# A change to a kernel

A Trainium2 kernel in raw Bass for eight cores. Each change is traced through the code before it is run; then its result is given, and at the end why.

## The inputs

From the reference program:

~~~python
D_MODEL = 1024
BATCH = 1
SEQ = 512
DEPTH = 1
GDN_HEADS = 4
GDN_DK = 64
GDN_DV = 64
GDN_CONV = 4
GDN_CHUNK = 64
MOBA_HEADS = 4
MOBA_HD = 64
MOBA_BLOCK = 256
MOBA_TOPK = 3
MOBA_QCHUNK = 32
MLA_HEADS = 4
MLA_Q_LORA = 192
MLA_KV_LORA = 128
MLA_NOPE = 64
MLA_ROPE = 32
MLA_V = 64
MLA_QBLOCK = 128
ROPE_THETA = 10000.0
S5_GROUP = 16
S5_GROUPS = 16
S5_WIDTH = S5_GROUP * S5_GROUPS
S5_STATE = 64
D_FF = 2816
FFN_CONV = 3
EPS = 1e-6
GDN_W = GDN_HEADS * GDN_DV
MOBA_W = MOBA_HEADS * MOBA_HD
MLA_W = MLA_HEADS * MLA_V
D_MIX = GDN_W + MOBA_W + MLA_W + S5_WIDTH
SPLITS = (GDN_HEADS * GDN_DK, GDN_HEADS * GDN_DK, GDN_W, GDN_W, GDN_HEADS, GDN_HEADS,
          MOBA_W, MOBA_W, MOBA_W,
          MLA_Q_LORA, MLA_KV_LORA, MLA_ROPE,
          S5_WIDTH)
N_IN = sum(SPLITS)
kernel_name = 'hymba_style_hybrid_trunk'
~~~

The reference program's inputs, by name, type and shape, before any split over the cores:

~~~text
x: float32 [1, 512, 1024]
norm1_g: float32 [1, 1024]
w_in: float32 [1, 1024, 2408]
gdn_conv_w: float32 [1, 4, 768]
gdn_a_log: float32 [1, 4]
gdn_dt_bias: float32 [1, 4]
gdn_norm_g: float32 [1, 64]
mla_q_norm_g: float32 [1, 192]
mla_w_uq: float32 [1, 192, 384]
mla_kv_norm_g: float32 [1, 128]
mla_w_ukv: float32 [1, 128, 512]
s5_lam_re: float32 [1, 16, 64]
s5_lam_im: float32 [1, 16, 64]
s5_b_re: float32 [1, 16, 64, 16]
s5_b_im: float32 [1, 16, 64, 16]
s5_c_re: float32 [1, 16, 16, 64]
s5_c_im: float32 [1, 16, 16, 64]
s5_d: float32 [1, 16, 16]
s5_log_dt: float32 [1, 16]
s5_glu_w: float32 [1, 256, 256]
s5_glu_b: float32 [1, 256]
w_out: float32 [1, 1024, 1024]
norm2_g: float32 [1, 1024]
ffn_w_up: float32 [1, 1024, 5632]
ffn_conv_w: float32 [1, 3, 5632]
ffn_w_down: float32 [1, 2816, 1024]
final_norm_g: float32 [1024]
~~~

## The kernel

This version passes the check below. Parts that the changes do not touch are left out, as marked.

~~~python
import math
from contextlib import ExitStack
import numpy as np
import concourse.bass as bass
from concourse import mybir
F32 = mybir.dt.float32
BF16 = mybir.dt.bfloat16
ALU = mybir.AluOpType
ACT = mybir.ActivationFunctionType
AX = mybir.AxisListType
CORES = 8
RING = 3
STRIP = 64
P = 128
L = 512
OWN = L // CORES
HALO = 2
WIN = OWN + HALO
W0 = L - WIN
PAD = WIN
D = 1024
KD = D // P
H = 4
HD = 64
PAIRS = H // 2
CH = 64
NCH = L // CH
QC = 2
QT = QC * CH
CONV = 4
QW = QT + CONV
LEVELS = 6
QLORA, KVLORA, ROPE, MLA_QK = 192, 128, 32, 96
G, GW, NS = 16, 16, 64
ST = G * NS // P
PROBS = 3
BLK = 4
DFF = 2816
JF = DFF // P
UPG = JF // 2
EPS = 1e-6
BIG = 1e30
ROUND = 1.5 * 2.0 ** 23
TWO_PI = (6.28125, 1.9350051879882812e-3, 3.0199159819567529e-7)
A_Q, A_K, A_V, A_Z, A_A, A_B, M_Q, M_K, M_V, C_Q, C_KV, C_KR, S_U = (
    0, 256, 512, 768, 1024, 1028, 1032, 1288, 1544, 1800, 1992, 2120, 2152)
MIX_ORDER = [0, 1, 6, 7, 2, 3, 4, 5]
WEAVE = """
m1.0.1 bt gkk.1 lt0 m2.0.1 lt1 uA:4 gkq.1 uA m1.0.2 lt2 gv.1 lt3 krope.0 uB:2 m2.0.2 uB:2 m1.1.0 uB:2
m1.0.3 uB:2 m1.1.1 z.0 su m2.0.3 m2.1.1 z.1 mk0:2 m1.0.4 horner.0 m1.1.2 mk0:2 m2.0.4 mk0:1 m2.1.2 mk0:2
m1.0.5 mk0:1 m1.1.3 cq m2.0.5 css m2.1.3 bu.0 yt.0 kvss m1.1.4 bu.1 zm:1 guw.0 zm:1 m2.1.4 zm:1 gpt.0 zm m1.1.5 scan.0 rec.0.0 mk1:2
m2.1.5 scan.1 rec.0.1 mk1:1 yt.1 scan.2 mk1:1 rec.0.2 mk1:1 cqn.0 guw.1 rec.0.3 mk1:1 rec.0.4 mk1:2 rec.0.5 mlaq gpt.1 y.0 rec.0.6 gelu.0 mlak0 rec.1.0
mlak1 rec.1.1 kcopy.0 glu.0 glu.1 mlavA gws.0 rec.1.2 mlavB gfin.0 rec.1.3 gout.0 score.0 rec.1.4 gfac.0
score.1 rec.1.5 gouT.0 score.2 diag.0 rec.1.6 out.2 gws.1 out.3 gfin.1 gout.1 gfac.1
pt.0 diag.1 score.3 out.0 pt.1 pv.0 gouT.1 diag.2 score.4 out.1 pt.2 pv.1 diag.3 score.5
pt.3 pv.2 diag.4 score.6 out.4 pt.4 pv.3 diag.5 score.7 out.5
pt.5 pv.4 diag.6 pt.6 pv.5 diag.7 pt.7 pv.6 out.6 pv.7 out.7
"""
CONSTS = [("ident", P), ("zeros", HALO), ("istack", CH), ("blockones", P), ("dmask", CH), ("level", LEVELS * CH),
          ("selbc", 2 * P), ("seltok", 16), ("scanmask", L), ("steps", P), ("ropec", L), ("ropes", L), ("bmask", 2),
          ("mask", L)]
CO, _at = {}, 0
for _n, _w in CONSTS:
    CO[_n] = _at
    _at += _w
CONST_COLS = _at
VECS = [("n1", KD), ("n2", KD), ("conv", CONV * 6), ("qn", 2), ("kvn", 1), ("glub", 2), ("sd", 2), ("gn", 1), ("lre", ST),
        ("lim", ST), ("ldt", ST), ("dtb", 1), ("alog", 1), ("sign", 1), ("taps", 3 * 2 * JF), ("b", 2 * ST * GW), ("c", 2 * ST * GW)]
VO, _at = {}, 0
for _n, _w in VECS:
    VO[_n] = _at
    _at += _w
VEC_COLS = _at
UNIT = 4 * D
IN_UNITS = 6
U_TOK, U_LATE = 2, 5
U_OUT0 = IN_UNITS
U_FFN0 = U_OUT0 + 2
DPU = 4
DOWNS = -(-JF // DPU)
FFN_ORDER = [("up", 0), ("up", 1)]
for _n in range(DOWNS):
    FFN_ORDER += [("up", _g) for _g in (2 * _n + 2, 2 * _n + 3) if _g < UPG] + [("down", _n)]
UNITS = U_FFN0 + len(FFN_ORDER)
WARM = 3
WUQ, WUKV, WGLU = 2 * D, 3 * D, 3 * D + 512
def constants(core):
    c = np.zeros((P, CONST_COLS), np.float32)
    def put(name, a):
        c[:a.shape[0], CO[name]:CO[name] + a.shape[1]] = a
    r = np.arange(P)
    j, i = r[:, None] % CH, np.arange(CH)[None, :]
    put("ident", np.eye(P, dtype=np.float32))
    put("istack", (j == i).astype(np.float32))
    put("blockones", (r[:, None] // HD == r[None, :] // HD).astype(np.float32))
    put("dmask", np.where(i >= j, 0.0, -BIG).astype(np.float32))
    for l in range(LEVELS):
        s = 1 << l
        m = (j > i) & (i // (2 * s) == j // (2 * s)) & (i // s != j // s)
        c[:, CO["level"] + CH * l:CO["level"] + CH * (l + 1)] = m
    for p in range(PAIRS):
        for a in range(2):
            h = 2 * p + a
            for base in (0, 32):
                c[base + h, CO["selbc"] + P * p + HD * a:CO["selbc"] + P * p + HD * (a + 1)] = 1.0
            for q in range(4):
                c[32 * q + h, CO["seltok"] + 8 * a + 2 * q + p] = 1.0
    put("scanmask", np.broadcast_to((np.arange(L) % CH != 0).astype(np.float32), (P, L)))
    put("steps", np.broadcast_to(np.arange(P, 0, -1).astype(np.float32), (P, P)))
    start = OWN * (core + 1) - L
    freq = np.float32(10000.0) ** (-np.arange(0, ROPE, 2, dtype=np.float32) / np.float32(ROPE))
    ang = np.maximum(np.arange(start, start + L), 0).astype(np.float32)[None, :] * freq.astype(np.float32)[:, None]
    cos, sin = np.cos(ang).astype(np.float32), np.sin(ang).astype(np.float32)
    put("ropec", np.tile(np.concatenate([cos, cos]), (4, 1)))
    put("ropes", np.tile(np.concatenate([-sin, sin]), (4, 1)))
    put("bmask", (r[:, None] // NS == np.arange(2)[None, :]).astype(np.float32))
    key, query = np.arange(L)[None, :], (W0 + np.arange(WIN))[:, None]
    real = (key + start >= 0) | (query + start < 0)
    put("mask", np.where((key <= query) & real, 0.0, -BIG).astype(np.float32))
    return c
def vectors(a):
    v = np.zeros((P, VEC_COLS), np.float32)
    def put(name, arr, row=0, col=0):
        v[row:row + arr.shape[0], VO[name] + col:VO[name] + col + arr.shape[1]] = arr
# ... lines 125 to 132 left out
    put("gn", np.tile(a["gdn_norm_g"][0][:, None], (2, 1)))
# ... lines 134 to 139 left out
    put("sign", -np.ones((H, 1), np.float32), row=96)
    put("taps", a["ffn_conv_w"][0].reshape(3 * 2 * JF, P).T)
    for r, name in enumerate(("s5_b_re", "s5_b_im")):
        b = a[name][0].reshape(ST, 2, NS, GW).transpose(1, 2, 0, 3).reshape(P, ST * GW)
        put("b", b, col=ST * GW * r)
    for r, name in enumerate(("s5_c_re", "s5_c_im")):
        b = a[name][0].reshape(ST, 2, GW, NS).transpose(1, 3, 0, 2).reshape(P, ST * GW)
        put("c", b, col=ST * GW * r)
    return v
def weight_units(a):
    w_in, u = a["w_in"][0], np.zeros((UNITS, P, UNIT), np.float32)
    def cols(at, n, width=P):
        t = np.zeros((KD, P, width), np.float32)
        t[:, :, :n] = w_in[:, at:at + n].reshape(KD, P, n)
        return t.transpose(1, 0, 2).reshape(P, KD * width)
# ... lines 155 to 161 left out
    both = np.concatenate([w_in[:, M_V:M_V + 256], w_in[:, S_U:S_U + 256]], 1)
    u[U_TOK] = both.reshape(KD, P, 512).transpose(1, 0, 2).reshape(P, UNIT)
    u[3] = np.concatenate(half(M_K) + half(S_U), 1)
    u[4] = np.concatenate(half(A_Z) + half(M_Q), 1)
# ... lines 166 to 175 left out
    for n in range(2):
        u[U_OUT0 + n] = out[4 * n:4 * n + 4].transpose(1, 0, 2).reshape(P, UNIT)
    up = a["ffn_w_up"][0].reshape(KD, P, 2, UPG, 256)
    up = up.transpose(3, 1, 0, 2, 4).reshape(UPG, P, UNIT)
    down = np.zeros((DPU * DOWNS, P, D), np.float32)
    down[:JF] = a["ffn_w_down"][0].reshape(JF, P, D)
    down = down.reshape(-1, DPU, P, D).transpose(0, 2, 1, 3).reshape(-1, P, UNIT)
    for i, (part, n) in enumerate(FFN_ORDER):
        u[U_FFN0 + i] = (up if part == "up" else down)[n]
    return u
_INS = ["x", "norm1_g", "w_in", "gdn_conv_w", "gdn_a_log", "gdn_dt_bias", "gdn_norm_g", "mla_q_norm_g",
# ... lines 187 to 189 left out
def hybrid_core(nc, a):
    ctx = ExitStack()
    with ctx:
        def sb(name, shape, dt=F32):
            return ctx.enter_context(nc.sbuf_tensor(name, shape, dt))
        def sem(name):
            return ctx.enter_context(nc.semaphore(name))
        def sems(name):
            return [sem(f"{name}{p}") for p in range(PAIRS)]
        const = sb("const", [P, CONST_COLS])
        vec = sb("vec", [P, VEC_COLS])
        ring = sb("ring", [P, RING, UNIT])
        hT = sb("hT", [P, KD, PAD + L])
        rstd = sb("rstd", [P, L])
# ... lines 204 to 217 left out
        GDN = 4 * 2 * L + 3 * L + 2 * 2 * QT
# ... lines 219 to 234 left out
        BC = 2 * ST * 2 * GW
# ... lines 236 to 256 left out
        conv = [magz[:].rearrange("p s t -> p (s t)")[:, 4 * OWN * b:4 * OWN * b + 4 * OWN].rearrange("p (m t) -> p m t", m=4)
                for b in range(2)]
        g_all = gkv[:].rearrange("p j t -> p (j t)")[:, 0:JF * OWN].rearrange("p (j t) -> p j t", j=JF)
        rstd_row = gate[:, 0, :]
        def frame(k, first=0, n=L):
            return hT[:, k, PAD + first:PAD + first + n]
        blocks_of, stack_of = [], []
        for p in range(PAIRS):
# ... lines 265 to 271 left out
            BLOCKED = at
# ... lines 273 to 280 left out
            s["vnew"] = gk[p][:, 2 * QT:3 * QT].rearrange("p (c v) -> p c v", c=QC)
            blocks_of.append(b)
            stack_of.append(s)
        k0_raw = stack_of[0]["U"].rearrange("p c i -> p (c i)")
        rA, rB = (mov[0:4].rearrange("p b n -> p (b n)")[:, L * n:L * n + L] for n in range(2))
        gate_arg, gate_log = (mov[0:100].rearrange("p b n -> p (b n)")[64:100, L * n:L * n + L] for n in range(2))
        rC, rD = (utok[0:4].rearrange("p b n -> p (b n)")[:, L * n:L * n + L] for n in range(2))
        squares = s5buf[:, 0:KD * L].rearrange("p (k t) -> p k t", k=KD)
        power = s5buf[:, 0:S5T].rearrange("p (r s t) -> p r s t", r=2, s=ST)
        tmp = s5buf[:, S5T:S5T + 4 * ST * WIN]
        prod = tmp.rearrange("p (m s t) -> p m s t", m=4, s=ST)
        zprod = tmp[:, 0:4 * L].rearrange("p (m s b c) -> p m s b c", m=4, s=ST // 2, b=BLK)
        rotated = s5buf[:, 0:2 * ST * WIN].rearrange("p (r n) -> p r n", r=2)
        apart = s5buf[:, 2 * ST * WIN:3 * ST * WIN].rearrange("p (f m t) -> p f m t", f=2, m=4)
        rot4 = rotated.rearrange("p r (s t) -> p r s t", s=ST)
        late = hT[:].rearrange("p k t -> p (k t)")
        k96 = late[0:MLA_QK, 0:H * L].rearrange("p (h t) -> p h t", h=H)
        mlav = late[:, H * L:H * L + D].rearrange("p (b n) -> p b n", b=BLK)
        prob = [late[0:WIN, H * L + D + L * b:H * L + D + L * b + L] for b in range(PROBS)]
        ropet = utok[:].rearrange("p b n -> p (b n)").rearrange("p (m t) -> p m t", m=2)
        x2T = utok[:].rearrange("p b n -> p (b n)")[:, 0:KD * WIN].rearrange("p (k t) -> p k t", k=KD)
        junk = mov[:].rearrange("p b n -> p (b n)")
        x2_squares = junk[:, 0:KD * WIN].rearrange("p (k t) -> p k t", k=KD)
        gain = rstd
        swapped = mix[0:32].rearrange("p k t -> p (k t)")[:, 0:L]
        y_sb = gkv[:].rearrange("p j t -> p (j t)")[:, JF * OWN:JF * OWN + L]
        slots = [[ring[:, r, :]] for r in range(RING)] + [[late[:, 0:UNIT]], [rot[:], s5w[:, 0:2 * D]]]
        slots += [[arena[:, UNIT * n:UNIT * n + UNIT]] for n in range(4)]
        S_FRAME, S_S5, S_GDN, S_S5BUF = RING, RING + 1, RING + 2, RING + 5
        FFN_SLOTS = [S_S5, S_S5BUF, U_LATE % RING, S_GDN, S_GDN + 1, S_GDN + 2, U_OUT0 % RING, S_FRAME,
                     (U_OUT0 + 1) % RING]
        ps = ctx.enter_context(nc.psum_tensor("ps", [P, 8 * L], F32))
        def bank(b, n=L, at=0):
            return ps[:, b * L + at:b * L + at + n]
        both_parts = ps[:, 4 * L:8 * L].rearrange("p (h q c a i) -> p h q c a i", h=2, q=PAIRS, c=NCH // 2, a=2)
        beta_k = utok[:].rearrange("p b n -> p (b n)").rearrange("p (c a i) -> p c a i", c=NCH, a=2)
        YT = ps[0:CH, 2 * L:4 * L].rearrange("p (c n) -> p c n", c=NCH)
        WB = ps[:, 2 * L:4 * L]
        s_x = [sem(f"frame_loaded{k}") for k in range(KD)]
        s_const, s_vec, s_win, s_gain, s_store = (sem(n) for n in (
            "constants_loaded", "vectors_loaded", "window_loaded", "gain_loaded", "stored"))
        slot_loaded = [sem(f"weights_loaded{s}") for s in range(RING + 6)]
        first_loaded = [sem(f"first_tile_loaded{m}") for m in range(3)]
        tile_done = sem("tile_in_psum")
        side_done, side_used = ({n: sem(f"{n}_{what}") for n in ("qss", "tok")} for what in ("in_psum", "used"))
        tile_used = [sem(f"tile_used{b}") for b in range(2)]
        act_step, dve_step, pool_step = sem("scalar_step"), sem("vector_step"), sem("pool_step")
        cleared, identity_set, blocks_clear, pad_clear, masks16 = (sem(n) for n in (
            "constants_set", "identity_set", "blocks_cleared", "pad_cleared", "bf16_masks_ready"))
        s_n1, sq_ready, sq_added, gained, raw_used, rms_ps, rstd_ready, h_ready, k0_conv = (sem(n) for n in (
            "gain1_loaded", "squares", "squares_added", "frame_times_gain", "unnormed_used", "square_sums", "rstd_ready",
            "h_ready", "k0_convolved"))
        conv0, silu_done, row_act, row_dve = (sem(n) for n in (
            "conv_first_tap", "silu_done", "rows_by_scalar", "rows_by_vector"))
        qsq, q_ready = sem("q_squares"), sem("q_normed")
        pre_ps, pre_act, pre_dve, late_ps, late_act, late_dve = (sems(n) for n in (
            "operands_in_psum", "operands_by_scalar", "operands_by_vector", "outputs_in_psum", "outputs_by_scalar",
            "outputs_by_vector"))
        K_NORMED, DECAY_ARG, BETA_K, LT_DONE, KW_KD_DONE, ATT_DONE, BETA_V = range(1, 8)
        K_SUMS, GAMMA, BETA, KK, KQ, V_TOKENS = range(1, 7)
        K_SQUARES, K_FACTOR, G_LAST, G_EXP, K_HALF, K_BLOCKS, DECAY = range(1, 8)
        U_W, W_T, TRANSITIONS, W_STATE, O_PS, O_T = range(1, 7)
        U_DONE, W_DONE, WT_DONE, PT_DONE, O_SQUARES, O_FACTOR = range(1, 7)
        V_NEW, O_SUMS, O_HALF, O_NORMED, MIXED = range(1, 6)
        GATE_LOGS, GAMMAS, LAST_LESS_GAMMA, BETA_DECAY = range(1, 5)
        qd_ready, vbd_ready, m1_ps, m1_ready, x_ready, yt_ps, invT_ready, m2_ps, kv_ps, state_ready = (sems(n) for n in (
            "qd_blocks", "v_blocks", "m1_ps", "m1_ready", "inverse", "inverse_transposed", "inverse_blocks", "m2_ps",
            "state_ps", "state_ready"))
        z_ready = sem("z_silu_ready")
        (s5_act, s5_dve, mag_ready, rot_ready, power_ready, bbd_ready, ct_ready, z_ps, z_used, zred_ready,
         bu_ps, rot_prod, rot_sum, apart_ready, unrot, xs_ready, y_ps, yd_ready, gelu_ready, glu_ps, glu_sig, s5mix,
         magz_ready, scanned) = (sem(n) for n in (
            "s5_by_scalar", "s5_by_vector", "decay_powers", "rotations", "powers", "b_blocks", "c_blocks",
            "block_states_ps", "block_states_used", "block_states", "bu_ps", "rotated_products",
            "rotated_sums", "inputs_apart", "unrotated_products", "states_ready", "y_ps", "y_plus_d", "gelu", "glu_ps",
            "glu_gate", "s5_mixed", "scan_decay", "states_scanned"))
        (cq_fac, kv_fac, cq_ready, kv_ready, q_copied, krot, kcopy) = (
            sem(n) for n in ("cq_factor", "ckv_factor", "cq_normed", "ckv_normed", "mla_q_copied", "rope_key",
                             "rope_key_copied"))
        sc_ps, sc_max, p_exp, diag_ready, pT_ps, pT_ready, pv_done, attmix = (sem(n) for n in (
            "scores", "scores_max", "prob_exp", "norm_diagonal", "prob_transposed", "probT_ready", "pv_done",
            "attention_mixed"))
        out_done, x2_ready, x2_sq, h2_ready = (sem(n) for n in ("out_product", "x2_ready", "x2_squares", "h2_ready"))
        up_done, up_scaled, up_tap, up_mid, up_conv, up_silu, g_ready, row_ps, row_ready, down_done = (
            sem(n) for n in ("up_in_psum", "up_scaled", "up_first_tap", "up_second_tap", "up_conv_done", "up_silu", "g_ready",
                             "norm_row_ps", "norm_row_ready", "down_done"))
        x3_sq, x3_sum, x3_fac, y_ready = (sem(n) for n in ("x3_squares", "x3_sums", "x3_factor", "out_ready"))
        def C(name, w=None, lo=0, hi=P, off=0):
            return const[lo:hi, CO[name] + off:CO[name] + off + (w or dict(CONSTS)[name])]
        def V(name, col=0, n=1, lo=0, hi=P):
            return vec[lo:hi, VO[name] + col:VO[name] + col + n]
        ident, istack = C("ident"), C("istack")
        S = lambda k: s5p[:, k, :]
        def blocks(t, c):
            return t[:, c].rearrange("p a i -> p (a i)")
        def flat(t):
            return t.rearrange("p c i -> p (c i)")
        def half(t, e):
            return t[HD * e:HD * e + HD]
        def ps3(b, n=NCH, at=0):
            return bank(b, n * CH, at).rearrange("p (c i) -> p c i", c=n)
        PARTS = {n: 8 for n in ("misc", "k0", "v0", "k1", "v1", "ckv", "mk0", "mk1", "mvA", "mvB", "uA", "uB")}
        PARTS.update(q=2, su=2, zm=4, cq=2)
        SUB = {"misc": (0, 0), "k0": (0, 1), "v0": (0, 2), "k1": (0, 3), "v1": (1, 0), "q": (1, 1), "ckv": (1, 3),
               "mk0": (3, 0), "mk1": (3, 1), "su": (3, 2), "zm": (4, 0), "cq": (5, 0)}
        SILU = ["k0", "v0", "q", "k1", "v1"]
        SIDE = {"qss": 2, "tok": 3}
        def done(name):
            return (side_done[name], 1) if name in SIDE else (tile_done, TN[name] + 1)
        def used(name):
            return (side_used[name], 1) if name in SIDE else (tile_used[TN[name] % 2], TN[name] // 2 + 1)
        def tile_bank(name):
            return SIDE[name] if name in SIDE else TN[name] % 2
        slot_of = [u % RING if u < U_FFN0 else FFN_SLOTS[(u - U_FFN0) % len(FFN_SLOTS)] for u in range(UNITS)]
        turn = [slot_of[:u + 1].count(slot_of[u]) for u in range(UNITS)]
        def loaded(u):
            return slot_loaded[slot_of[u]], 16 * len(slots[slot_of[u]]) * turn[u]
        def slot(u):
            return slots[slot_of[u]][0]
        def weights_at(u, at, n):
            pieces = slots[slot_of[u]]
            piece, at = divmod(at, UNIT // len(pieces))
            return pieces[piece][:, at:at + n]
        def tile(name):
            return [("proj", (name, i)) for i in range(PARTS.get(name, 1))] + [("evac", name)]
        def planned(text):
            steps, parts = [], {}
            for word in text.split():
                name, _, n = word.partition(":")
                step, *args = name.split(".")
                if args:
                    args = tuple(int(x) for x in args)
                    steps.append((step, args[0] if len(args) == 1 else args))
                    continue
                first, whole = parts.get(name, 0), PARTS.get(name, 1)
                parts[name] = min(first + int(n or whole), whole)
                steps += [("proj", (name, i)) for i in range(first, parts[name])]
                if parts[name] == whole:
                    steps.append(("evac", name))
            return steps
        ORDER = [("rms", 0)] + tile("misc")[:8] + [("s5coef", 0), ("rmssum", 0), ("evac", "misc"), ("norm", 0), ("rows", 0)]
        ORDER += tile("k0") + [("rows", 1)] + tile("v0") + [("rows", 2), ("s5tab", 0)] + tile("q")
        ORDER += [("rows", 3), ("silu", "k0"), ("silu", "v0"), ("silu", "q"), ("identity", 0)] + tile("k1") + tile("tok")
        ORDER += [("s5bar", 0)] + tile("v1")[:4] + [("gnorm", 0)] + tile("v1")[4:6] + tile("qss")[:1] + tile("v1")[6:]
        ORDER += [("gates", 0), ("evac", "qss"), ("s5mag", 0)] + tile("ckv")[:5]
        ORDER += [("gkk", 0)] + tile("ckv")[5:] + [("silu", "k1"), ("silu", "v1")] + tile("mvA")[:3] + [("gkq", 0)]
        ORDER += tile("mvA")[3:] + [("gv", 0), ("s5pow", 0), ("gnorm", 1)] + tile("mvB")[:3] + [("m1", (0, 0))] + tile("mvB")[3:5]
        ORDER += [("gates", 1)] + tile("mvB")[5:]
        ORDER += planned(WEAVE)
        OUTS = [arg for step, arg in ORDER if step == "out"]
        TILES = [arg for step, arg in ORDER if step == "evac" and arg not in SIDE]
        TN = {n: i for i, n in enumerate(TILES)}
        UNIT_FREE = {0: [done("k1")], 1: [done("ckv")], 2: [done("uB")], 3: [done("mk1")], 4: [done("zm")],
                     5: [done("mlavB"), (glu_ps, 2)]}
        for n in range(2):
            UNIT_FREE[U_OUT0 + n] = [(out_done, max(i + 1 + (i == KD - 1) for i, k in enumerate(OUTS) if k // 4 == n))]
        for i, (part, n) in enumerate(FFN_ORDER):
            UNIT_FREE[U_FFN0 + i] = [(up_done if part == "up" else down_done, n + 1)]
        def slot_free(u):
            if turn[u] > 1:
                return UNIT_FREE[max(v for v in range(u) if slot_of[v] == slot_of[u])]
            first = {S_FRAME: [(pv_done, 2 * H)], S_S5: [(y_ps, 1)], S_S5BUF: [(y_ps, 1)]}
            first.update({S_GDN + n: [(late_dve[p], MIXED) for p in range(1 if n == 0 else PAIRS)] for n in range(3)})
            return first.get(slot_of[u], [])
        def head_of(u):
            return u // H, u % H
        SCALE = (HD ** -0.5, MLA_QK ** -0.5)
        wide_free = {}
        last = None
        count = [0, 0]
        for step, arg in ORDER:
            key = (step, arg)
            if step == "m1" and arg[1] or step == "yt":
                p = arg if step == "yt" else arg[0]
                wide_free[key] = last
                count[p] += 2
                last = (invT_ready[p], count[p])
            elif step == "guw":
                wide_free[key] = last
                last = (late_act[arg], W_DONE)
            elif step == "gpt":
                wide_free[key] = last
                last = (late_act[arg], PT_DONE)
        block = ctx.enter_context(nc.Block())
        @block.sync
        def _(sp):
            sp.dma_start(n1[:], a["vectors"][:, 0:KD]).then_inc(s_n1, 16)
            for k in range(KD):
                sp.dma_start(frame(k), a["frame"][k]).then_inc(s_x[k], 16)
                if k == 0:
                    sp.dma_start(slot(0)[:, 0:D], a["weights"][0][:, 0:D]).then_inc(first_loaded[0], 16)
            sp.dma_start(vec[:], a["vectors"]).then_inc(s_vec, 16)
            for m in range(1, 3):
                sp.dma_start(slot(0)[:, D * m:D * m + D], a["weights"][0][:, D * m:D * m + D]).then_inc(first_loaded[m], 16)
            sp.dma_start(const[:], a["constants"]).then_inc(s_const, 16)
            sp.dma_start(slot(0)[:, 3 * D:], a["weights"][0][:, 3 * D:]).then_inc(loaded(0)[0], 16)
            for u in range(1, UNITS):
                for s, n in slot_free(u):
                    sp.wait_ge(s, n)
                if u == U_FFN0:
                    sp.wait_ge(*used("mlaq"))
                    sp.dma_start(x2T.rearrange("p k t -> p (k t)"), a["window"]).then_inc(s_win, 16)
                pieces = slots[slot_of[u]]
                n = UNIT // len(pieces)
                for i, piece in enumerate(pieces):
                    m = n if u < UNITS - 1 else min(n, D * (JF - DPU * (DOWNS - 1)) - n * i)
                    if m > 0:
                        sp.dma_start(piece[:, 0:m], a["weights"][u][:, n * i:n * i + m]).then_inc(loaded(u)[0], 16)
                if u == U_FFN0 + len(FFN_SLOTS):
                    sp.wait_ge(kv_ready, 1)
                    for hf in range(2):
                        sp.dma_start(gain[OWN * hf:OWN * hf + OWN, :],
                                     a["gain"][:, L * hf:L * hf + L].broadcast_to([OWN, L])).then_inc(s_gain, 16)
            sp.wait_ge(y_ready, 1)
            for hf in range(2):
                sp.dma_start(a["out"][:, L * hf:L * hf + L], y_sb[OWN * hf:OWN * hf + OWN, :]).then_inc(s_store, 16)
            sp.wait_ge(s_store, 32)
        @block.tensor
        def _(pe):
            def mm(out, lhsT, rhs, start=True, stop=True):
                return pe.matmul(out, lhsT, rhs, start=start, stop=stop)
            def strips(out, lhsT, rhs, start=True, stop=True):
                for at in range(0, lhsT.shape[-1], STRIP):
                    ins = mm(out[at:at + STRIP], lhsT[:, at:at + STRIP], rhs, start, stop)
                return ins
            def weights_of(name):
                if name in ("misc", "k0", "v0"):
                    pe.wait_ge(first_loaded[SUB[name][1]], 16)
                elif name in SUB:
                    pe.wait_ge(*loaded(SUB[name][0]))
                elif name in ("mvA", "mvB", "uA", "uB"):
                    pe.wait_ge(*loaded(U_TOK))
            def project(name, i):
                b, ins = tile_bank(name), None
                if i == 0:
                    weights_of(name)
                    if name not in SIDE and TN[name] >= 2:
                        pe.wait_ge(*used(TILES[TN[name] - 2]))
                if name in ("misc", "k0", "v0", "k1", "v1", "ckv", "mk0", "mk1"):
                    u, sub = SUB[name]
                    if name == "misc":
                        pe.wait_ge(gained, i + 1)
                    if name == "v0":
                        pe.wait_ge(h_ready, i + 1)
                    ins = mm(bank(b), slot(u)[:, D * sub + P * i:D * sub + P * i + P], frame(i), i == 0, i == KD - 1)
                    if name == "k0" and i < KD - 1:
                        ins.then_inc(raw_used, 1)
                elif name in ("mvA", "mvB", "uA", "uB"):
# ... lines 529 to 532 left out
                    for k in (k0, k0 + 1):
                        ins = mm(bank(b, 256, 256 * (m % 2)), frame(k, first, P),
                                 slot(U_TOK)[:, 512 * k + col:512 * k + col + 256], k == 0, k == KD - 1)
                elif name in ("q", "su", "zm", "cq"):
                    u, sub = SUB[name]
                    n, m_rows = (QW, P) if name == "q" else (WIN, QLORA - P if name == "cq" and i else P)
                    for k in range(KD):
                        w = slot(u)[:, D * (sub + i) + P * k:D * (sub + i) + P * k + m_rows]
                        ins = strips(bank(b, n, n * i)[0:m_rows], w, frame(k, L - n, n), k == 0, k == KD - 1)
                elif name == "qss":
# ... lines 543 to 569 left out
                elif name == "mlaq":
                    pe.wait_ge(cq_ready, 2)
                    for m in range(4):
                        w = slot(U_LATE)[:, WUQ + P * m:WUQ + P * m + P]
                        w1 = slot(U_LATE)[0:64, WUQ + 512 + P * m:WUQ + 512 + P * m + P]
                        strips(bank(b, WIN, WIN * m), w, cq[:, 0], True, False)
                        ins = strips(bank(b, WIN, WIN * m), w1, cq[0:64, 1], False, True)
                elif name in ("mlak0", "mlak1"):
                    pe.wait_ge(kv_ready, 1)
                    m = WUKV + P * int(name[-1])
                    ins = mm(bank(b), slot(U_LATE)[:, m:m + P], ckv[:])
                else:
                    for m in range(2):
                        t = 2 * (name == "mlavB") + m
                        ins = mm(bank(b, 256, 256 * m), ckv[:, P * t:P * t + P],
                                 slot(U_LATE)[:, WUKV + 256:WUKV + 512])
                if i == PARTS.get(name, 1) - 1:
                    ins.then_inc(done(name)[0], 1)
            def inverse_transposed(p, l, key):
                s = stack_of[p]
                pe.wait_ge(x_ready[p], l + 1)
                if wide_free[key]:
                    pe.wait_ge(*wide_free[key])
                for c in range(NCH):
                    ins = pe.transpose(YT[:, c, :], s["X"][:, c], ident)
                ins.then_inc(yt_ps[p], 1)
            def col(p, c, w=CH, at=0):
                return bank(4 + p, w, at + w * c)
            mixed = {6: (s5mix, 1), 7: (s5mix, 2), 0: (late_dve[0], MIXED), 1: (late_dve[1], MIXED)}
            mixed.update({2 + pr: (attmix, pr + 1) for pr in range(4)})
            for step, arg in ORDER:
# ... lines 601 to 758 left out
                elif step == "glu" and arg == 0:
                    pe.wait_ge(gelu_ready, 2)
                    pe.wait_ge(*loaded(U_LATE))
                    for f in range(2):
                        w = slot(U_LATE)[:, WGLU + P * f:WGLU + P * f + P]
                        w1 = slot(U_LATE)[:, WGLU + 256 + P * f:WGLU + 256 + P * f + P]
                        strips(bank(7, WIN, WIN * f), w, su[:, 0], True, False)
                        strips(bank(7, WIN, WIN * f), w1, su[:, 1], False, True).then_inc(glu_ps, 1)
                elif step == "out":
# ... lines 768 to 770 left out
                    pe.wait_ge(*mixed[k])
                    pe.wait_ge(*loaded(U_OUT0 + arg // 4))
                    for m in range(KD):
                        w = slot(U_OUT0 + arg // 4)[:, D * (arg % 4) + P * m:D * (arg % 4) + P * m + P]
                        ins = strips(bank(2 + m // 4, WIN, WIN * (m % 4)), w, mix[:, k],
                                     arg == OUTS[0] and m % 4 == 0, arg == OUTS[-1] and m % 4 == 3)
# ... lines 777 to 794 left out
                    if m == 0:
                        r = slice(HD * (h % 2), HD * (h % 2) + HD)
                        q_, k_ = moq[r, h // 2], mok[r, h // 2]
                    else:
                        q_, k_ = q96[:, h], k96[:, h]
                    mm(bank(6 + u % 2)[0:WIN], q_, k_, True, False)
                    mm(bank(6 + u % 2)[0:WIN], ident16[:], mask16[:], False, True).then_inc(sc_ps, 1)
                elif step == "pt":
                    u = arg
                    pe.wait_ge(diag_ready, u + 1)
                    if u == 0:
                        pe.wait_ge(*used(TILES[-2]))
                        pe.wait_ge(*used(TILES[-1]))
                    else:
                        pe.wait_ge(pT_ready, u)
                    for k in range(BLK):
                        ins = strips(bank(0, WIN, WIN * k), prob[u % PROBS][:, P * k:P * k + P], diag[:, u % PROBS])
                    ins.then_inc(pT_ps, 1)
                elif step == "pv":
                    u = arg
                    m, h = head_of(u)
                    e, pr = h % 2, u // 2
                    pe.wait_ge(pT_ready, u + 1)
                    if u == 0:
                        pe.wait_ge(*used("mvB"))
                    if u == H:
                        pe.wait_ge(*used("mlavB"))
                    if pr and e == 0:
                        pe.wait_ge(attmix, pr)
                    v_ = mov if m == 0 else mlav
                    out = bank(1, WIN)[HD * e:HD * e + HD]
                    for k in range(BLK):
                        ins = mm(out, v_[:, k, HD * h:HD * h + HD], probT[:, u % 2, k], k == 0, k == BLK - 1)
                    ins.then_inc(pv_done, 1)
            pe.wait_ge(h2_ready, 2)
            def up_group(g, u):
                pe.wait_ge(*loaded(u))
                if g == 1:
                    pe.wait_ge(x2_sq, 1)
                    for k in range(KD):
                        ins = mm(bank(6, WIN), ones[:], x2_squares[:, k], k == 0, k == KD - 1)
                    ins.then_inc(row_ps, 1)
                if g >= 2:
                    pe.wait_ge(up_scaled, g - 1)
                for m in range(4):
                    for k in range(KD):
                        ins = strips(bank(4 + g % 2, WIN, WIN * m), weights_at(u, L * k + P * m, P), h2T[:, k],
                                     k == 0, k == KD - 1)
                ins.then_inc(up_done, 1)
            def halves(lhsT, rhs, start, stop):
                for hf in range(2):
                    ins = mm(bank(0)[OWN * hf:OWN * hf + OWN], lhsT, rhs[hf], start, stop)
                return ins
            def down_part(n, u):
                pe.wait_ge(*loaded(u))
                if n == 0:
                    for k in range(4):
                        for hf in range(2):
                            mm(bank(0, P, P * k)[OWN * hf:OWN * hf + OWN], x2T[:, 4 * hf + k, HALO:WIN], ident, k == 0, False)
                for j in range(DPU * n, min(DPU * n + DPU, JF)):
                    if j % 2 == 0:
                        pe.wait_ge(g_ready, j // 2 + 1)
                    ins = halves(g_all[:, j], [weights_at(u, D * (j % DPU) + L * hf, L) for hf in range(2)], False,
                                 j == JF - 1)
                ins.then_inc(down_done, 1)
            for i, (part, n) in enumerate(FFN_ORDER):
                (up_group if part == "up" else down_part)(n, U_FFN0 + i)
            pe.wait_ge(x3_sq, 1)
            for hf in range(2):
                ins = mm(bank(1, 1)[OWN * hf:OWN * hf + OWN], istack, stat[:, 2:3])
            ins.then_inc(x3_sum, 1)
        @block.scalar
        def _(act):
            chain_n = [0]
            def link(ins):
                chain_n[0] += 1
                ins.then_inc(act_step, 1)
                act.wait_ge(act_step, chain_n[0])
            def use_ln_exp():
                act.preload_act_table_set("natural_log_exp_and_others")
            use_ln_exp()
            act.wait_ge(cleared, 5)
            def inverse_blocks(p):
                for e in range(2):
                    act.activation(half(blocks_of[p]["Y"], e)[:, :, e, :], YT[:, :, CH * e:CH * e + CH],
                                   ACT.Copy).then_inc(invT_ready[p], 1)
            conv_n, mask_done = 0, False
            for step, arg in ORDER:
                if step == "s5coef":
                    act.wait_ge(s_vec, 16)
                    act.activation(S(2), V("ldt", n=ST), ACT.Exp).then_inc(s5_act, 1)
                    act.wait_ge(s5_dve, 1)
                    act.activation(S(9), S(3), ACT.Exp).then_inc(s5_act, 1)
# ... lines 888 to 907 left out
                elif step == "evac":
                    name = arg
                    b = tile_bank(name)
                    if name == "misc":
                        continue
                    if name not in ("qss", "tok", "k0"):
                        act.wait_ge(*done(name))
# ... lines 915 to 1108 left out
            def tile_of(g, m):
                return m // 2 * JF + 2 * g + m % 2
            for g in range(UPG):
                act.wait_ge(up_scaled, g + 1)
                if g >= 2:
                    act.wait_ge(g_ready, g - 1)
                for m in range(4):
                    act.activation(conv[g % 2][:, m], up_sb[g % 2][:, m, HALO:WIN], ACT.Copy,
                                   scale=V("taps", 2 * 2 * JF + tile_of(g, m))).then_inc(up_tap, 1)
                act.wait_ge(up_conv, 4 * g + 2)
                act.activation(conv[g % 2][:, 0:2], conv[g % 2][:, 0:2], ACT.Silu).then_inc(up_silu, 1)
            use_ln_exp()
            act.wait_ge(down_done, DOWNS)
            act.activation(junk[:, 0:L], bank(0), ACT.Square, accum_out=stat[:, 2:3]).then_inc(x3_sq, 1)
            act.wait_ge(x3_sum, 1)
# ... lines 1124 to 1126 left out
        def _(dve):
            chain_n = [0]
            def link(ins):
                chain_n[0] += 1
                ins.then_inc(dve_step, 1)
                dve.wait_ge(dve_step, chain_n[0])
            def taps(dst, b, at, col, name):
                for tap, back in ((2, 1), (1, 2), (0, 3)):
                    n = dst.shape[1]
                    skip = max(0, back - at)
                    src = k0_raw[:, 0:n - skip] if name == "k0" else bank(b, n - skip, at + skip - back)
                    ins = dve.scalar_tensor_tensor(dst[:, skip:], src,
                                                   V("conv", 6 * tap + col), dst[:, skip:], ALU.mult, ALU.add)
                    if back < 3:
                        link(ins)
                return ins
            def tokc(q, p, e=None):
                v = tok[:] if e is None else tok[64 * e:64 * e + 64]
                return v[:, :, q, p:p + 1].broadcast_to([P if e is None else 64, NCH, CH])
            conv_n = 0
            for step, arg in ORDER:
                if step == "s5coef":
                    dve.wait_ge(s_vec, 16)
                    dve.tensor_scalar(S(0), V("lre", n=ST), -1e-4, None, ALU.min)
                    link(dve.tensor_copy(S(1), V("lim", n=ST)))
                    dve.wait_ge(s5_act, 1)
# ... lines 1153 to 1157 left out
                    for part in TWO_PI:
                        link(dve.scalar_tensor_tensor(S(6), S(5), -part, src, ALU.mult, ALU.add))
                        src = S(6)
                    link(dve.tensor_scalar(S(6), S(6), math.pi, -math.pi, ALU.min, ALU.max))
                    link(dve.scalar_tensor_tensor(S(16), S(6), -1.0, S(6), ALU.mult, ALU.max))
                    dve.tensor_scalar(S(16), S(16), -1.0, math.pi / 2, ALU.mult, ALU.add).then_inc(s5_dve, 1)
# ... lines 1164 to 1269 left out
                elif step == "gates":
# ... lines 1271 to 1278 left out
                    dve.scalar_tensor_tensor(s["DT"], s["DT"], 0.0, C("dmask").unsqueeze(1).broadcast_to([P, NCH, CH]),
                                             ALU.min, ALU.add).then_inc(pre_dve[p], 1)
                    dve.wait_ge(pre_dve[p], K_NORMED)
                    dve.wait_ge(pre_ps[p], BETA)
# ... lines 1283 to 1363 left out
                elif step == "z":
# ... lines 1365 to 1367 left out
                    mine = slice(ST // 2 * arg, ST // 2 * arg + ST // 2)
                    for m, (zi, bi) in enumerate(((0, 0), (1, 1), (0, 1), (1, 0))):
                        z = bank(6 + zi).rearrange("p (s b c) -> p s b c", s=ST // 2, b=BLK)
                        coef = bbd[:, bi, mine].rearrange("p s g c -> p s (g c)").unsqueeze(2).broadcast_to(
# ... lines 1372 to 1378 left out
                elif step == "bu":
# ... lines 1380 to 1383 left out
                    bu = [bank(6 + r, ST // 2 * WIN).rearrange("p (s t) -> p s t", t=WIN) for r in range(2)]
                    for m, (r, t) in enumerate(((0, rotc), (1, rots), (0, rots), (1, rotc))):
                        ins = dve.tensor_tensor(prod[:, m, mine], bu[r], t[:, mine, 0:WIN], ALU.mult)
                    ins.then_inc(rot_prod, 1)
# ... lines 1388 to 1442 left out
            for g in range(UPG):
# ... lines 1444 to 1447 left out
                for tap, tap_sem, out_sem in ((1, up_tap, up_mid), (0, up_mid, up_conv)):
                    for m in range(4):
                        dve.wait_ge(tap_sem, 4 * g + (4 if tap else m + 1))
                        t = conv[g % 2][:, m]
                        dve.scalar_tensor_tensor(t, up_sb[g % 2][:, m, tap:tap + OWN],
                                                 V("taps", 2 * JF * tap + m // 2 * JF + 2 * g + m % 2), t, ALU.mult,
                                                 ALU.add).then_inc(out_sem, 1)
                dve.wait_ge(up_conv, 4 * g + 4)
# ... lines 1456 to 1464 left out
            def link(ins):
                chain_n[0] += 1
                ins.then_inc(pool_step, 1)
                pool.wait_ge(pool_step, chain_n[0])
            def copy(out, src):
                return pool.tensor_scalar(out, src, 1.0, 0.0, ALU.mult, ALU.add)
# ... lines 1471 to 1580 left out
def kernel(**inputs):
# ... lines 1582 to 1585 left out
    nc = _bacc.Bacc("TRN2", target_bir_lowering=False, num_devices=1)
    shared = {"weights": weight_units(a), "vectors": vectors(a), "gain": _np.ascontiguousarray(a["final_norm_g"][None, :])}
    x = _np.concatenate([_np.zeros((L - OWN, D), _np.float32), a["x"][0]])
    maps = []
    for core in range(CORES):
        frame = x[OWN * core:OWN * core + L]
        maps.append(dict(shared, frame=_np.ascontiguousarray(frame.T.reshape(KD, P, L)),
                         window=_np.ascontiguousarray(frame[W0:].T.reshape(KD, P, WIN).transpose(1, 0, 2).reshape(P, KD * WIN)),
                         constants=constants(core)))
    aps = {n: nc.dram_tensor(n, arr.shape, F32, kind="ExternalInput").ap() for n, arr in maps[0].items()}
    aps["out"] = nc.dram_tensor("out", (OWN, D), F32, kind="ExternalOutput").ap()
# ... lines 1597 to 1600 left out
~~~

## The check

Each version is built for the chip and then run in the instruction-level simulator with its race detector on. The run must end, and the outputs must be finite and agree with the reference within bounds. A version can fail by a data race, a semaphore race, a deadlock, NaN or inf, wrong values, a read of memory that it has not written, or a refusal by the build. The simulator fills memory that was never written with NaN and refuses most reads of bytes that still belong to an earlier tile. The race detector takes semaphore waits and drains, with what follows from them, as order. Queue order serves between TensorE's matmuls and transposes, except in the row-tile case below; on another engine it does not order a compute instruction's write after an earlier compute instruction's read, whatever the distance. It also counts as data races, when nothing orders them, two engines on one PSUM bank and 32-partition quadrant, reads included; two matmuls from different row tiles of one tiling mode into one bank and quadrant; and two Pool instructions in which different Q7 cores both read or both write the same 16 partitions, the cores being counted from each operand's start partition. A wait on an engine's compute instruction covers its earlier compute instructions. Most reads of SBUF or PSUM bytes last written under another tensor's name are refused, padding included.

## Change 1, to the kernel above

~~~diff
--- before.py
+++ after.py
@@ -83,6 +83,8 @@
     FFN_ORDER += [("up", _g) for _g in (2 * _n + 2, 2 * _n + 3) if _g < UPG] + [("down", _n)]
 UNITS = U_FFN0 + len(FFN_ORDER)
 WARM = 3
+PART = D
+AHEAD = 2
 WUQ, WUKV, WGLU = 2 * D, 3 * D, 3 * D + 512
 def constants(core):
     c = np.zeros((P, CONST_COLS), np.float32)
@@ -320,6 +322,7 @@
         s_const, s_vec, s_win, s_gain, s_store = (sem(n) for n in (
             "constants_loaded", "vectors_loaded", "window_loaded", "gain_loaded", "stored"))
         slot_loaded = [sem(f"weights_loaded{s}") for s in range(RING + 6)]
+        slot_odd = [sem(f"odd_parts_loaded{s}") for s in range(RING + 6)]
         first_loaded = [sem(f"first_tile_loaded{m}") for m in range(3)]
         tile_done = sem("tile_in_psum")
         side_done, side_used = ({n: sem(f"{n}_{what}") for n in ("qss", "tok")} for what in ("in_psum", "used"))
@@ -393,8 +396,11 @@
             return SIDE[name] if name in SIDE else TN[name] % 2
         slot_of = [u % RING if u < U_FFN0 else FFN_SLOTS[(u - U_FFN0) % len(FFN_SLOTS)] for u in range(UNITS)]
         turn = [slot_of[:u + 1].count(slot_of[u]) for u in range(UNITS)]
+        transfers = [(1, 0) if u < U_FFN0 else (2, 2) if u < UNITS - 1 else (1, 1) for u in range(UNITS)]
         def loaded(u):
-            return slot_loaded[slot_of[u]], 16 * len(slots[slot_of[u]]) * turn[u]
+            return slot_loaded[slot_of[u]], 16 * sum(transfers[v][0] for v in range(u + 1) if slot_of[v] == slot_of[u])
+        def odd_loaded(u):
+            return slot_odd[slot_of[u]], 16 * sum(transfers[v][1] for v in range(u + 1) if slot_of[v] == slot_of[u])
         def slot(u):
             return slots[slot_of[u]][0]
         def weights_at(u, at, n):
@@ -474,18 +480,23 @@
                 sp.dma_start(slot(0)[:, D * m:D * m + D], a["weights"][0][:, D * m:D * m + D]).then_inc(first_loaded[m], 16)
             sp.dma_start(const[:], a["constants"]).then_inc(s_const, 16)
             sp.dma_start(slot(0)[:, 3 * D:], a["weights"][0][:, 3 * D:]).then_inc(loaded(0)[0], 16)
+            sent = []
             for u in range(1, UNITS):
                 for s, n in slot_free(u):
                     sp.wait_ge(s, n)
                 if u == U_FFN0:
                     sp.wait_ge(*used("mlaq"))
                     sp.dma_start(x2T.rearrange("p k t -> p (k t)"), a["window"]).then_inc(s_win, 16)
-                pieces = slots[slot_of[u]]
-                n = UNIT // len(pieces)
-                for i, piece in enumerate(pieces):
-                    m = n if u < UNITS - 1 else min(n, D * (JF - DPU * (DOWNS - 1)) - n * i)
-                    if m > 0:
-                        sp.dma_start(piece[:, 0:m], a["weights"][u][:, n * i:n * i + m]).then_inc(loaded(u)[0], 16)
+                if u < U_FFN0:
+                    sp.dma_start(slot(u), a["weights"][u]).then_inc(loaded(u)[0], 16)
+                    continue
+                parts = sum(transfers[u])
+                for n in range(parts):
+                    landed, whole = odd_loaded(u) if n % 2 else loaded(u)
+                    if len(sent) >= AHEAD:
+                        sp.wait_ge(*sent[-AHEAD])
+                    sp.dma_start(weights_at(u, PART * n, PART), a["weights"][u][:, PART * n:PART * n + PART]).then_inc(landed, 16)
+                    sent.append((landed, whole - 16 * ((parts - 1 - n) // 2)))
                 if u == U_FFN0 + len(FFN_SLOTS):
                     sp.wait_ge(kv_ready, 1)
                     for hf in range(2):
@@ -829,6 +840,7 @@
             pe.wait_ge(h2_ready, 2)
             def up_group(g, u):
                 pe.wait_ge(*loaded(u))
+                pe.wait_ge(*odd_loaded(u))
                 if g == 1:
                     pe.wait_ge(x2_sq, 1)
                     for k in range(KD):
@@ -847,6 +859,7 @@
                 return ins
             def down_part(n, u):
                 pe.wait_ge(*loaded(u))
+                pe.wait_ge(*odd_loaded(u))
                 if n == 0:
                     for k in range(4):
                         for hf in range(2):
~~~

### Trace

1. The diff, hunk by hunk.
 - Module: `PART = D` (1024) and `AHEAD = 2` are new.
 - Semaphores: `slot_odd`, nine more, one per weight slot.
 - `transfers`, `loaded(u)`, `odd_loaded(u)`: the targets become sums of even and odd transfers per slot.
 - SP loop: units 1 to 7 go as one DMA each. Units 8 and up go as 1024-column parts, alternating `slot_loaded` and `slot_odd`, with a wait on `sent[-AHEAD]`.
 - `up_group` and `down_part`: one added PE wait each, on `odd_loaded(u)`.

2. Sizes. `JF` = 22, `UPG` = 11, `DOWNS` = 6. `FFN_ORDER` has 11 ups and 6 downs, 17 entries, so `UNITS` = 8 + 17 = 25 and `U_FFN0` = 8. `FFN_SLOTS` is [4, 8, 2, 5, 6, 7, 0, 3, 1]. Units 8 to 16 take those in order; 17 to 24 take 4, 8, 2, 5, 6, 7, 0, 3.

3. Do the parts cover each unit? `UNIT` = 4096, so (2, 2) gives four parts at 0, 1024, 2048, 3072. Unit 24 is down 5, with j = 20 and 21. The old code moved min(4096, 1024 * 2) = 2048 columns, and (1, 1) gives parts at 0 and 1024. PE reads `D * (j % DPU) + L * hf`, columns 0 to 2047. All bytes that are read are written.

4. The two-piece slot 4, `[rot[:], s5w[:, 0:2 * D]]`: `weights_at` does `divmod(at, 2048)`. Offsets 0 and 1024 stay in piece 0; 2048 and 3072 become (1, 0) and (1, 1024). A 1024-wide part never straddles a piece. PE fetches through the same function, so both sides agree, and the writes go under the same tensor names as before.

5. Units 1 to 7: `slot(u)` is `ring[:, r, :]`, 4096 wide, matched by `a["weights"][u]`. The `continue` skips the gain branch, which fires only at u = 17. Targets: slot 0 holds units 0, 3, 6, with `loaded` = 16, 32, 48; slot 1 holds 1, 4, 7, with 16, 32, 48; slot 2 holds 2, 5, with 16, 32. The old formula, 16 * 1 * turn, gives the same. Unit 0's transfer at `slot(0)[:, 3 * D:]` still adds 16, as `transfers[0]` = (1, 0) says.

6. FFN targets. Unit 8, slot 4: even 32, odd 32. Unit 17, slot 4 again: 64 and 64. Unit 14, slot 0: even 16 * (1 + 1 + 1 + 2) = 80, odd 32. Unit 23, slot 0: even 112, odd 64. Unit 24, slot 3: unit 15 gave 32 and 32, so 48 and 48. The DMAs issued add exactly these amounts.

7. Can a partial completion of two DMAs on one semaphore satisfy a wait early? The Trainium skill's DMA page warns that two DMAs in flight sharing a semaphore can fill each other's count. First trip, unit 8: part 0 is issued with `sent` empty, and part 1 with one entry, so neither waits. Their semaphores differ. Before part 2, `sent[-2]` is part 0 with threshold 32 - 16 * (3 // 2) = 16 on the even semaphore; only part 0 has been issued there, so 16 means it landed whole. Before part 3, part 1 has threshold 32 - 16 * (2 // 2) = 16 on the odd one, likewise. Parts 2 and 3 store 32, since (1 // 2) and (0 // 2) are 0.

8. Across units: unit 9 part 0 waits for unit 8 part 2 (even, 32), and part 1 waits for unit 8 part 3 (odd, 32). Middle, unit 14: part 2 waits for 80 - 16 = 64 on `slot_loaded[0]`, reached only by 48 plus part 0. Is the 48 complete by then? `slot_free(14)` takes `UNIT_FREE[6]`, an `out_done` count following products that waited on `loaded(6)` = 48. Last, unit 24: part 0 waits for unit 23 part 2 (112), part 1 for unit 23 part 3 (64). Thus no semaphore ever has two unfinished DMAs from this loop.

9. Does PE see whole data? It waits for both totals before its first matmul of the unit. The even total is reached only after part 2, and part 0 had landed before part 2 was issued; the odd side is the same. Unit 24 has one part on each semaphore, both awaited.

10. Slot reuse. `slot_free(u)` is waited before any part of u is sent, and all parts follow on SP's queue. Unit 17 overwrites slot 4 only after `up_done` reaches 1, whose matmuls are at or before the increment in PE order and follow PE's waits on both semaphores. So increments of unit 17 also come after every wait of unit 8 by PE; SP's waits for unit 8's last parts were passed at unit 9. First uses of slots 3 to 8 keep their conditions (`pv_done`, `y_ps`, `late_dve`).

11. Can the new SP waits stall a cycle? Each targets a DMA already issued, which depends on no engine once sent. The window DMA still precedes unit 8's parts and the gain DMAs still follow unit 17. SP's engine waits keep their order, so PE reaching `pe.wait_ge(*loaded(u))` finds the loads coming. No cycle arises.

12. Semaphore space: the printed declarations come to about 145, and nine more give about 154, below the 256 the Trainium skill's overview page states. Names `odd_parts_loaded0` to `8` are distinct from the rest printed. `PART` does not collide with the dict `PARTS`. The inner `n` is rebound only after `slot_free`'s loop is done.

13. Legality: parts are plain fp32 copies on 128 partitions with contiguous 4096-byte rows, issued from SP. No PSUM operand is involved.

14. Other users of `loaded`: `weights_of`, `glu` and `out` name units below 8, whose targets are unchanged by step 5. The left-out project lines do not bear on FFN units in what is printed.

15. Weighing: the riskiest access is PE's read of unit 14's columns in slot 0 behind two counters; `sp.wait_ge(*sent[-AHEAD])` keeps each counter to one open DMA and `pe.wait_ge(*odd_loaded(u))` covers the odd half. No fault was found, so the forecast is a pass.

Verdict before the run: it passes the check (chance of passing: 95 in 100).

### Result

The version passed the check. It also gave the right result on a Trainium2 chip.

## Why change 1 passed

A near version failed with a semaphore race:

~~~text
SemaphoreRace: SP (I-85) waits for semaphore $117 weights_loaded4 >= 16, which can be met by SP (I-82) (incremented it to 16) and also by SP (I-83) (incremented it to 32): on hardware the wait may pass after either.
~~~

From that version to this one:

~~~diff
--- before.py
+++ after.py
@@ -323,4 +323,5 @@
             "constants_loaded", "vectors_loaded", "window_loaded", "gain_loaded", "stored"))
         slot_loaded = [sem(f"weights_loaded{s}") for s in range(RING + 6)]
+        slot_odd = [sem(f"odd_parts_loaded{s}") for s in range(RING + 6)]
         first_loaded = [sem(f"first_tile_loaded{m}") for m in range(3)]
         tile_done = sem("tile_in_psum")
@@ -396,7 +397,9 @@
         slot_of = [u % RING if u < U_FFN0 else FFN_SLOTS[(u - U_FFN0) % len(FFN_SLOTS)] for u in range(UNITS)]
         turn = [slot_of[:u + 1].count(slot_of[u]) for u in range(UNITS)]
-        transfers = [1 if u < U_FFN0 else UNIT // PART if u < UNITS - 1 else JF - DPU * (DOWNS - 1) for u in range(UNITS)]
+        transfers = [(1, 0) if u < U_FFN0 else (2, 2) if u < UNITS - 1 else (1, 1) for u in range(UNITS)]
         def loaded(u):
-            return slot_loaded[slot_of[u]], 16 * sum(transfers[v] for v in range(u + 1) if slot_of[v] == slot_of[u])
+            return slot_loaded[slot_of[u]], 16 * sum(transfers[v][0] for v in range(u + 1) if slot_of[v] == slot_of[u])
+        def odd_loaded(u):
+            return slot_odd[slot_of[u]], 16 * sum(transfers[v][1] for v in range(u + 1) if slot_of[v] == slot_of[u])
         def slot(u):
             return slots[slot_of[u]][0]
@@ -488,10 +491,11 @@
                     sp.dma_start(slot(u), a["weights"][u]).then_inc(loaded(u)[0], 16)
                     continue
-                landed, whole = loaded(u)
-                for n in range(transfers[u]):
+                parts = sum(transfers[u])
+                for n in range(parts):
+                    landed, whole = odd_loaded(u) if n % 2 else loaded(u)
                     if len(sent) >= AHEAD:
                         sp.wait_ge(*sent[-AHEAD])
                     sp.dma_start(weights_at(u, PART * n, PART), a["weights"][u][:, PART * n:PART * n + PART]).then_inc(landed, 16)
-                    sent.append((landed, whole - 16 * (transfers[u] - 1 - n)))
+                    sent.append((landed, whole - 16 * ((parts - 1 - n) // 2)))
                 if u == U_FFN0 + len(FFN_SLOTS):
                     sp.wait_ge(kv_ready, 1)
@@ -837,4 +841,5 @@
             def up_group(g, u):
                 pe.wait_ge(*loaded(u))
+                pe.wait_ge(*odd_loaded(u))
                 if g == 1:
                     pe.wait_ge(x2_sq, 1)
@@ -855,4 +860,5 @@
             def down_part(n, u):
                 pe.wait_ge(*loaded(u))
+                pe.wait_ge(*odd_loaded(u))
                 if n == 0:
                     for k in range(4):
~~~

It holds because no weight semaphore has two of this loop's DMAs in flight at once. The weakest place is `sp.wait_ge(*sent[-AHEAD])`: with `AHEAD = 2`, one later part can still be in flight when the wait runs. The line that keeps it right is `landed, whole = odd_loaded(u) if n % 2 else loaded(u)`. For unit 8, part 0 and part 2 raise the slot 4 even semaphore, and parts 1 and 3 the odd one. Part 2 goes out only after the even count reaches 16, which part 0 alone can supply.

The near version put all four parts on `slot_loaded[4]`. Its wait for 16 came with parts 0 and 1 both sent. The message says the wait can be met by I-82 and also by I-83; these are likely parts 0 and 1, and I-85 the wait before part 2. The deciding rule stands in the message and on the DMA skill page: DMAs in flight that share a semaphore can fill each other's count, so a part awaited while a later, uncounted one is in flight, whose increment is ordered neither after the wait nor after the counted increments, needs its own.

`pe.wait_ge(*odd_loaded(u))` makes PE wait for the odd half too. In the near version PE still waited for the full 64 of unit 8, so the early wait likely loosened only the pacing; no run of it on a chip is shown.

The trace in hindsight. The forecast was right. Steps 7 and 8 decided it: they ran the thresholds for units 8, 9, 14 and 24 and showed that one semaphore never carries two unfinished parts. Step 9 added that PE awaits both totals. One sentence overreaches: step 8 closes with "no semaphore ever has two unfinished DMAs from this loop", but at unit 17 the loop also sends the two gain DMAs, and both raise `s_gain`; the claim holds for the weight semaphores, which are the ones this change touches. Recounted: 25 units; even and odd targets 32 and 32 for unit 8, 80 and 32 for unit 14, 112 and 64 for unit 23, 48 and 48 for unit 24; 145 printed semaphores plus nine. Step 14 touched on left-out `project` lines without resting on them. The pass confirms that the split counters and the coverage of two-piece slot 4 hold under the checker, and the chip gave the right result.

To carry over. When one load is cut into several DMAs paced by a wait on an earlier part, check which increments can reach that wait's value; a part still in flight that the wait does not count, and whose increment is ordered neither after the wait nor after the counted increments, must raise a different semaphore from the part being awaited, and the consumer must know every part complete, as here by waiting for the full total on each.
